# A change to a kernel

A Trainium2 kernel in Tile. Each change is traced through the code before it is run; then its result is given, and at the end why.

## The inputs

From the reference program:

~~~python
D_MODEL = 2048
BATCH = 1
SEQ = 512
DEPTH = 1
D_HGRN = D_MODEL // 2
HGRN_HEAD_DIM = 128
HGRN_HEADS = D_HGRN // HGRN_HEAD_DIM
D_POOL = D_MODEL - D_HGRN
POOL_WINDOWS = (2, 4, 8, 16)
POOL_GROUPS = len(POOL_WINDOWS)
POOL_GROUP_DIM = D_POOL // POOL_GROUPS
D_MIX = D_HGRN + D_POOL
D_IN = 4 * D_HGRN + D_POOL
D_FF = ((8 * D_MODEL // 3 + 255) // 256) * 256
CONV_WIDTH = 3
CHUNK = 64
N_MOD = 6
EPS = 1e-6
kernel_name = 'hymba_style_hgrn2_pool_hybrid'
_drawn_inputs = setup_inputs
def setup_inputs(seed: int = 0):
    key = jax.random.key(seed)
    ks = jax.random.split(key, 17)
    f32 = jnp.float32
    def nrm(k, shape, scale):
        return jax.random.normal(k, shape, f32) * scale
    def gain(k, shape):
        return 1.0 + 0.02 * jax.random.normal(k, shape, f32)
    return {
        'x': nrm(ks[0], (BATCH, SEQ, D_MODEL), 1.0),
        'c': nrm(ks[1], (BATCH, D_MODEL), 1.0),
        'ada_w': nrm(ks[2], (DEPTH, D_MODEL, N_MOD * D_MODEL), 0.5 * D_MODEL ** -0.5),
        'ada_b': nrm(ks[3], (DEPTH, N_MOD * D_MODEL), 0.01),
        'mix_norm_g': gain(ks[4], (DEPTH, D_MODEL)),
        'w_in': nrm(ks[5], (DEPTH, D_MODEL, D_IN), D_MODEL ** -0.5),
        'hgrn_lower_bounds': nrm(ks[6], (DEPTH, D_HGRN), 0.1),
        'hgrn_norm_g': gain(ks[7], (DEPTH, HGRN_HEAD_DIM)),
        'pool_w': nrm(ks[8], (DEPTH, POOL_GROUPS, POOL_GROUP_DIM, POOL_GROUP_DIM), POOL_GROUP_DIM ** -0.5),
        'pool_scale': gain(ks[9], (DEPTH, D_POOL)),
        'w_out': nrm(ks[10], (DEPTH, D_MIX, D_MODEL), D_MIX ** -0.5),
        'ffn_norm_g': gain(ks[11], (DEPTH, D_MODEL)),
        'w_up': nrm(ks[12], (DEPTH, D_MODEL, 2 * D_FF), D_MODEL ** -0.5),
        'conv_w': nrm(ks[13], (DEPTH, CONV_WIDTH, D_FF), CONV_WIDTH ** -0.5),
        'conv_b': nrm(ks[14], (DEPTH, D_FF), 0.01),
        'w_down': nrm(ks[15], (DEPTH, D_FF, D_MODEL), D_FF ** -0.5),
        'final_norm_g': gain(ks[16], (D_MODEL,)),
    }
def setup_inputs(seed=0):
    import zlib
    import numpy as np
    out = dict(_drawn_inputs(seed))
    spreads = {}
    factors = {'ada_b': 4.686,
     'mix_norm_g': 8.0,
     'hgrn_norm_g': 28.116,
     'pool_scale': 24.282,
     'ffn_norm_g': 23.299,
     'conv_b': 64.0,
     'final_norm_g': 8.374}
    for name, (base, spread) in spreads.items():
        noise = np.random.default_rng([zlib.crc32(name.encode()), seed]).standard_normal(out[name].shape)
        drawn = base * np.exp(spread * noise) if base else spread * noise
        out[name] = jnp.asarray(drawn.astype(out[name].dtype))
    for name, factor in factors.items():
        out[name] = (out[name] * factor).astype(out[name].dtype)
    return out
~~~

## The kernel

This version passes the check below. Lines that stand in the diff are not repeated here, as marked.

~~~python
# ... lines 1 to 4 stand in the diff
from concourse._compat import with_exitstack
F32 = mybir.dt.float32
F32R = mybir.dt.float32r
U8 = mybir.dt.uint8
AF = mybir.ActivationFunctionType
ALU = mybir.AluOpType
P = 128
T = 512
KT = 16
# ... lines 14 to 42 stand in the diff
        return ph.tile([P, T], F32, tag="sm", name="sm")
    cs = cp.tile([P, C_N], F32, name="cs")
    nc.sync.dma_start(cs, cst)
    mk = cp.tile([P, len(MASKED) * 256], U8, name="mk")
    ident = cs[:, C_ID:C_ID + P]
    eps = cp.tile([P, 1], F32, name="eps")
    V.memset(eps, EPS)
    ones_m = cp.tile([P, P], F32, name="ones_m")
    V.memset(ones_m, 1.0 / (P * KT))
    ones_h = cp.tile([P, P], F32, name="ones_h")
    V.memset(ones_h, 1.0 / (P * P))
    ca = [rp.tile([P, U], F32, tag="raw", name="ca") for _ in range(2)]
    for i in range(2):
# ... lines 56 to 77 stand in the diff
    V.tensor_tensor(lp, lp, lr, op=ALU.mult)
    V.tensor_tensor(lbt, lp, lp, op=ALU.subtract)
# ... lines 80 to 116 stand in the diff
        E.matmul(o, wL, mH, start=False, stop=stop)
    def rstd_of(ps):
        r = tt()
        A.activation(r, ps, AF.Ln, bias=eps)
        A.activation(r, r, AF.Exp, scale=-0.5)
        return r
    def split(src, pool=False):
        h = hp.tile([P, T], F32R, tag="hh", name="hh")
        l = hp.tile([P, T], F32R, tag="hl", name="hl")
# ... lines 126 to 418 stand in the diff
    for k in range(KT):
        t = tt()
# ... lines 421 to 463 stand in the diff
    for f in range(KT):
        (G if f % 3 == 2 else V).tensor_tensor(x1[f], x1[f], rb, op=ALU.mult)
        nc.sync.dma_start(out[f], x1[f])
def _layout(inputs):
    import numpy as np
    def ac(a):
        return np.ascontiguousarray(a)
    def cols(v):
        return v.reshape(-1, P).T
    x = ac(inputs["x"][0].T).reshape(KT, P, T)
    ada = ac(inputs["ada_w"][0].T).reshape(96, P, KT * P)
    def std(w):
        k, f = w.shape
        w = w.reshape(2, k // 2 // P, P, f // P, P).transpose(3, 0, 2, 1, 4)
        return ac(w).reshape(2 * (f // P), P, U)
    w = inputs["w_in"][0]
    seg = [w[:, i * 1024:(i + 1) * 1024] for i in range(5)]
    qf = np.stack([seg[0].reshape(2048, NH, P), seg[1].reshape(2048, NH, P)], axis=2)
# ... lines 482 to 488 stand in the diff
    w_up = std(np.stack([inputs["w_up"][0][:, :NJ * P].reshape(2048, NJ, P),
                         inputs["w_up"][0][:, NJ * P:].reshape(2048, NJ, P)], axis=2).reshape(2048, 2 * NJ * P))
    w_down = ac(inputs["w_down"][0].reshape(NJ, P, KT, P).transpose(2, 1, 0, 3)).reshape(KT, P, NJ * P)
    cw = inputs["conv_w"][0]
    t = np.arange(16)
    cst = np.concatenate([
        cols(inputs["mix_norm_g"][0]), cols(inputs["ada_b"][0]), cols(inputs["ffn_norm_g"][0]),
        cols(inputs["final_norm_g"]), cols(inputs["hgrn_lower_bounds"][0]), cols(inputs["hgrn_norm_g"][0]),
        cols(inputs["pool_scale"][0]), cols(cw[0]), cols(cw[1]), cols(cw[2]), cols(inputs["conv_b"][0]),
        np.eye(P, dtype=np.float32), np.broadcast_to((1.0 / (t + 1)).astype(np.float32), (P, 16)),
    ], axis=1)
    s = np.arange(P)[:, None]
    ms = []
    for h in MASKED:
        j = np.arange(64)[None, :]
# ... lines 504 to 510 stand in the diff
    import concourse.tile as _tile
    from concourse import mybir as _mybir
    from concourse.bass_utils import run_bass_kernel_spmd as _run
    nc = _bacc.Bacc("TRN2", target_bir_lowering=False, num_devices=1)
    arrays, args = {}, []
    for i, a in enumerate(_layout({k: _np.asarray(v) for k, v in inputs.items()})):
        arrays[f"in_{i}_dram"] = a
        args.append(nc.dram_tensor(f"in_{i}_dram", a.shape, _mybir.dt.from_np(a.dtype), kind="ExternalInput").ap())
    args.append(nc.dram_tensor("out_0_dram", (KT, P, T), F32, kind="ExternalOutput").ap())
    with _tile.TileContext(nc) as tc:
        trunk_kernel(tc, *args)
    r = _run(nc, [arrays], core_ids=[0])
    o = _np.asarray(r.results[0]["out_0_dram"])
    return _np.ascontiguousarray(o.reshape(KT * P, T).T).reshape(1, T, KT * P)
~~~

## The check

Each version is built for the chip and then run in the instruction-level simulator with its race detector on. The run must end, and the outputs must be finite and agree with the reference within bounds. A version can fail by a data race, a semaphore race, a deadlock, NaN or inf, wrong values, a read of memory that it has not written, or a refusal by the build. The simulator fills memory that was never written with NaN and refuses most reads of bytes that still belong to an earlier tile. Tile gives a tile its slot at its first write; tiles of one tag take their slots in the order in which the code first writes them, while other ready work may be reordered; a deadlock over slots is found when the kernel is built.

## Change 1, to the kernel above

~~~diff
--- before.py
+++ after.py
@@ -1,4 +1,5 @@
 from contextlib import ExitStack
+from functools import partial
 import concourse.bass as bass
 import concourse.tile as tile
 from concourse import mybir
@@ -14,29 +15,32 @@
 NH = 8
 NCH = T // P
 NJ = 44
-JCH = (9, 9, 9, 9, 8)
+JCH = (8, 8, 8, 8, 8, 4)
 TW = T + 16
 EPS = 1e-6
 LEVELS = (1, 2, 4, 8, 16, 32, 64)
 MASKED = (1, 2, 4, 8, 16)
 U = 1024
+BORD = [0, 1, 2, 3, 8, 9, 10, 11, 4, 5, 12, 13, 6, 7, 14, 15]
 C_G1, C_AB, C_G2, C_FG = 0, 16, 112, 128
 C_LB, C_NG, C_PS, C_CW, C_CB = 144, 152, 153, 161, 293
 C_ID, C_IC, C_N = 337, 465, 481
 @with_exitstack
-def trunk_kernel(ctx: ExitStack, tc: tile.TileContext, x, c, ada, w_in, pool_w, w_out, w_up, w_down, cst, msk, out):
+def trunk_kernel(ctx: ExitStack, tc: tile.TileContext, x, c, ada, w_in, w_qft, pool_w, w_out, w_up, w_down, cst, msk, out):
     nc = tc.nc
     V, A, G, E = nc.vector, nc.scalar, nc.gpsimd, nc.tensor
     cp = ctx.enter_context(tc.tile_pool(name="cp", bufs=1))
     sp = ctx.enter_context(tc.tile_pool(name="sp", bufs=1))
-    tp = ctx.enter_context(tc.tile_pool(name="tp", bufs=39))
+    tp = ctx.enter_context(tc.tile_pool(name="tp", bufs=40))
     hp = ctx.enter_context(tc.tile_pool(name="hp", bufs=16))
-    rp = ctx.enter_context(tc.tile_pool(name="rp", bufs=8))
-    wp = ctx.enter_context(tc.tile_pool(name="wp", bufs=3))
-    pm = ctx.enter_context(tc.tile_pool(name="pm", bufs=5, space=bass.MemoryType.PSUM))
-    ph = ctx.enter_context(tc.tile_pool(name="ph", bufs=3, space=bass.MemoryType.PSUM))
+    rp = ctx.enter_context(tc.tile_pool(name="rp", bufs=6))
+    wp = ctx.enter_context(tc.tile_pool(name="wp", bufs=4))
+    pm = ctx.enter_context(tc.tile_pool(name="pm", bufs=4, space=bass.MemoryType.PSUM))
+    ph = ctx.enter_context(tc.tile_pool(name="ph", bufs=4, space=bass.MemoryType.PSUM))
     def tt(dt=F32, n=T):
         return tp.tile([P, TW], dt, tag="t", name="t")[:, :n]
+    def th():
+        return sp.tile([P, 256], F32, tag="th", bufs=6, name="th")
     def mm_ps():
         return pm.tile([P, T], F32, tag="mm", name="mm")
     def sm_ps():
@@ -56,22 +60,12 @@
         nc.sync.dma_start(ca[i], c[:, i * U:(i + 1) * U].partition_broadcast(P))
     for i in range(2):
         A.activation(ca[i], ca[i], AF.Silu)
-    xs = []
-    for k in range(KT):
-        t = tt()
-        nc.sync.dma_start(t, x[k])
-        xs.append(t)
-    mf = tt(n=len(MASKED) * 64)
-    nc.sync.dma_start(mf, msk)
-    for i in range(len(MASKED)):
-        V.tensor_copy(mk[:, i * 256:(i + 1) * 256].rearrange("p (n c) -> p n c", n=NCH),
-                      mf[:, i * 64:(i + 1) * 64].unsqueeze(1).broadcast_to([P, NCH, 64]))
     lbt = cp.tile([P, NH], F32, name="lbt")
     oml = cp.tile([P, NH], F32, name="oml")
     lp = cp.tile([P, NH], F32, name="lp")
     lr = cp.tile([P, NH], F32, name="lr")
     lraw = cs[:, C_LB:C_LB + NH]
-    A.preload_act_table_set("natural_log_exp_and_others")
+    tc.keep_in_program_order(A.preload_act_table_set("natural_log_exp_and_others"))
     V.tensor_tensor(lp, lraw, lraw, op=ALU.subtract)
     A.activation(lp, lp, AF.Exp)
     V.reciprocal(lr, lp)
@@ -80,37 +74,42 @@
     V.tensor_scalar(lbt, lbt, 0.0, 1.0, ALU.max, ALU.min)
     V.tensor_scalar(oml, lbt, -1.0, 1.0, ALU.mult, ALU.add)
     mods = [cp.tile([P, KT], F32, name=f"mod{i}") for i in range(6)]
-    def ada_tile(m, k):
+    def gemv(src, vec):
         a = sp.tile([P, 2], F32, tag="acc", bufs=4, name="acc")
         for i in range(2):
             r = rp.tile([P, U], F32, tag="raw", name="raw")
-            nc.sync.dma_start(r, ada[m * KT + k][:, i * U:(i + 1) * U])
-            V.scalar_tensor_tensor(out=r, in0=r, scalar=1.0, in1=ca[i], op0=ALU.mult, op1=ALU.mult,
+            nc.sync.dma_start(r, src[:, i * U:(i + 1) * U])
+            V.scalar_tensor_tensor(out=r, in0=r, scalar=1.0, in1=vec[i], op0=ALU.mult, op1=ALU.mult,
                                    accum_out=a[:, i:i + 1])
+        return a
+    def ada_tile(m, k):
+        a = gemv(ada[m * KT + k], ca)
         b = cs[:, C_AB + m * KT + k:C_AB + m * KT + k + 1]
         V.scalar_tensor_tensor(out=mods[m][:, k:k + 1], in0=a[:, 0:1], scalar=a[:, 1:2], in1=b,
                                op0=ALU.add, op1=ALU.add)
     class Stream:
-        def __init__(self, aps, ahead=4, prep=2):
-            self.aps, self.ahead, self.prep = aps, ahead, prep
-            self.raw, self.hl, self.nr, self.np = {}, {}, 0, 0
-        def get(self, i, pool_low=False):
-            while self.nr < len(self.aps) and self.nr <= i + self.ahead:
+        def __init__(self, aps, ahead, prep):
+            self.subs = [(i, h) for i, ap in enumerate(aps) for h in range(ap.shape[-1] // T)]
+            self.aps, self.ahead, self.prep, self.eng = aps, ahead, prep, V
+            self.raw, self.hl, self.nr, self.np, self.i = {}, {}, 0, 0, -1
+        def get(self):
+            self.i += 1
+            while self.nr < len(self.aps) and self.nr <= self.subs[min(self.i + self.prep, len(self.subs) - 1)][0] + self.ahead:
                 ap = self.aps[self.nr]
                 r = rp.tile([P, U], F32, tag="raw", name="raw")
                 nc.sync.dma_start(r[:, :ap.shape[-1]], ap)
                 self.raw[self.nr] = r
                 self.nr += 1
-            while self.np < len(self.aps) and self.np <= i + self.prep:
-                n = self.aps[self.np].shape[-1]
-                r = self.raw.pop(self.np)
-                h = wp.tile([P, U], F32R, tag="wh", name="wh")
-                l = wp.tile([P, U], F32R, tag="wl", name="wl")
-                A.copy(h[:, :n], r[:, :n])
-                (G if pool_low else V).tensor_tensor(l[:, :n], r[:, :n], h[:, :n].bitcast(F32), op=ALU.subtract)
+            while self.np < len(self.subs) and self.np <= self.i + self.prep:
+                n, hf = self.subs[self.np]
+                r = self.raw[n][:, hf * T:(hf + 1) * T]
+                h = wp.tile([P, T], F32R, tag="wh", name="wh")
+                l = wp.tile([P, T], F32R, tag="wl", name="wl")
+                A.copy(h, r)
+                self.eng.tensor_tensor(l, r, h.bitcast(F32), op=ALU.subtract)
                 self.hl[self.np] = (h, l)
                 self.np += 1
-            return self.hl.pop(i)
+            return self.hl.pop(self.i)
     def mm3(o, wH, wL, mH, mL, start, stop):
         E.matmul(o, wH, mH, start=start, stop=False)
         E.matmul(o, wH, mL, start=False, stop=False)
@@ -126,293 +125,422 @@
         A.copy(h, src)
         (G if pool else V).tensor_tensor(l, src, h.bitcast(F32), op=ALU.subtract)
         return h, l
-    ssq = sm_ps()
-    for k in range(KT):
-        s = tt()
-        A.activation(s, xs[k], AF.Square)
-        E.matmul(ssq, ones_m, s, start=k == 0, stop=k == KT - 1)
-    rb = rstd_of(ssq)
-    st1 = Stream([w_in[i] for i in range(80)], ahead=1, prep=0)
-    accs = [mm_ps() for _ in range(5)] + [sm_ps() for _ in range(3)]
-    hs = []
+    def sumsq(ssa, k, t, eng):
+        if k == 0:
+            A.activation(ssa, t, AF.Square)
+        else:
+            s = tt()
+            A.activation(s, t, AF.Square)
+            eng.tensor_tensor(ssa, ssa, s, op=ALU.add)
+    units = [w_in[i] for i in range(80)] + [w_out[2 * f + i] for i in range(2) for f in range(KT)]
+    j0, ups, downs = 0, [], []
+    for jc in JCH:
+        ups.append([w_up[i] for i in range(4 * j0, 4 * (j0 + jc))])
+        downs.append([w_down[f][:, j0 * P:(j0 + jc) * P] for f in range(KT)])
+        j0 += jc
+    units += ups[0]
+    for i in range(len(JCH)):
+        if i + 1 < len(JCH):
+            units += ups[i + 1][:4]
+        units += downs[i]
+        if i + 1 < len(JCH):
+            units += ups[i + 1][4:]
+    st = Stream(units, ahead=0, prep=2)
+    accs = [mm_ps() for _ in range(4)] + [sm_ps() for _ in range(4)]
+    xs, hs = [], []
+    ssa = tt()
     for k in range(KT):
         ada_tile(1, k)
+        xt = tt()
+        nc.sync.dma_start(xt, x[k])
         a1 = sp.tile([P, 1], F32, tag="a1", bufs=4, name="a1")
         V.scalar_tensor_tensor(out=a1, in0=mods[1][:, k:k + 1], scalar=1.0, in1=cs[:, C_G1 + k:C_G1 + k + 1],
                                op0=ALU.add, op1=ALU.mult)
-        ada_tile(0, k)
-        G.tensor_tensor(xs[k], xs[k], rb, op=ALU.mult)
-        A.activation(xs[k], xs[k], AF.Identity, scale=a1, bias=mods[0][:, k:k + 1])
-        hs.append(split(xs[k]))
-        wH, wL = st1.get(k, pool_low=True)
+        sumsq(ssa, k, xt, G)
+        A.activation(xt, xt, AF.Identity, scale=a1)
+        xs.append(xt)
+        hs.append(split(xt))
         for f in range(8):
-            sl = slice(f * P, (f + 1) * P)
+            if f % 4 == 0:
+                wH, wL = st.get()
+            sl = slice((f % 4) * P, (f % 4 + 1) * P)
             mm3(accs[f], wH[:, sl], wL[:, sl], hs[k][0], hs[k][1], k == 0, k == KT - 1)
-    del xs
-    st1.ahead, st1.prep = 4, 2
-    kb = rp.tile([P, U], F32, tag="raw", name="kb")
-    G.memset(kb, 0.0)
-    kbuf = [kb[:, :T], kb[:, T:]]
+    st.ahead, st.prep, st.eng = 1, 3, G
+    mf = tt(n=len(MASKED) * 64)
+    nc.sync.dma_start(mf, msk)
+    for i in range(len(MASKED)):
+        G.tensor_copy(mk[:, i * 256:(i + 1) * 256].rearrange("p (n c) -> p n c", n=NCH),
+                      mf[:, i * 64:(i + 1) * 64].unsqueeze(1).broadcast_to([P, NCH, 64]))
+    raw_z = {}
+    for f in range(8):
+        z = tt()
+        if f == 0:
+            A.copy(z, accs[0])
+            nps = mm_ps()
+            E.matmul(nps, ones_m, ssa, start=True, stop=True)
+            rb0 = rstd_of(nps)
+            V.tensor_tensor(z, z, rb0, op=ALU.mult)
+        else:
+            V.tensor_tensor(z, accs[f], rb0, op=ALU.mult)
+        raw_z[f] = z
+    del accs
+    kb = [cp.tile([P, T], F32, name=f"kb{i}") for i in range(4)]
+    for b in kb:
+        G.memset(b, 0.0)
     qs, ks, lfs, vs, ys = {}, {}, {}, {}, {}
-    def log_sig(ps):
+    biases = cp.tile([P, KT], F32, name="biases")
+    ngs = cp.tile([P, 1], F32, name="ngs")
+    V.tensor_scalar(ngs, cs[:, C_NG:C_NG + 1], float(P) ** -0.5, None, ALU.mult)
+    def log_sig(z):
         a = tt()
-        A.activation(a, ps, AF.Abs)
+        A.activation(a, z, AF.Abs)
         A.activation(a, a, AF.Exp, scale=-1.0)
         A.activation(a, a, AF.Ln, bias=1.0)
-        V.scalar_tensor_tensor(out=a, in0=ps, scalar=0.0, in1=a, op0=ALU.min, op1=ALU.subtract)
+        V.scalar_tensor_tensor(out=a, in0=z, scalar=0.0, in1=a, op0=ALU.min, op1=ALU.subtract)
         return a
-    def silu(ps):
-        a = log_sig(ps)
+    def silu(z):
+        a = log_sig(z)
         A.activation(a, a, AF.Exp)
-        V.tensor_tensor(a, a, ps, op=ALU.mult)
+        V.tensor_tensor(a, a, z, op=ALU.mult)
         return a
-    def fin_q(hd, ps):
-        qs[hd] = silu(ps)
-    def fin_f(hd, ps):
-        m = log_sig(ps)
+    def biased(f):
+        z = raw_z.pop(f)
+        if f < KT:
+            b = BORD.index(f)
+            V.tensor_scalar(z, z, biases[:, b:b + 1], None, ALU.add)
+        return z
+    def fin_q(hd):
+        qs[hd] = silu(biased(2 * hd + (hd >= 4) * 8))
+    def fin_f(hd):
+        z = biased(2 * hd + 1 + (hd >= 4) * 8)
+        m = log_sig(z)
         kk = tt()
-        V.tensor_tensor(kk, m, ps, op=ALU.subtract)
+        V.tensor_tensor(kk, m, z, op=ALU.subtract)
         A.activation(kk, kk, AF.Exp)
         V.tensor_scalar(kk, kk, oml[:, hd:hd + 1], None, ALU.mult)
-        b = tt()
-        A.activation(b, ps, AF.Exp, scale=-1.0)
-        A.activation(b, b, AF.Ln, scale=lbt[:, hd:hd + 1], bias=1.0)
-        V.tensor_tensor(m, m, b, op=ALU.add)
+        A.activation(z, z, AF.Exp, scale=-1.0)
+        A.activation(z, z, AF.Ln, scale=lbt[:, hd:hd + 1], bias=1.0)
+        V.tensor_tensor(m, m, z, op=ALU.add)
         ks[hd], lfs[hd] = kk, m
+    def chunks(t):
+        return t.rearrange("p (n t) -> p n t", n=NCH)
     def hgrn(hd):
+        fin_q(hd)
+        yield False
+        fin_f(hd)
+        yield False
         q, kk, c_ = qs.pop(hd), ks.pop(hd), lfs.pop(hd)
-        sc = tt()
-        d = sm_ps()
-        for n in range(NCH):
-            sl = slice(n * P, (n + 1) * P)
-            E.matmul(d[:, sl], kk[:, sl], q[:, sl], start=True, stop=True)
-        idb = ident.unsqueeze(1).broadcast_to([P, NCH, P])
-        V.tensor_tensor(sc.rearrange("p (n t) -> p n t", n=NCH), d.rearrange("p (n t) -> p n t", n=NCH), idb, op=ALU.mult)
-        yield
-        for li, h in enumerate(LEVELS):
+        f0 = (hd % 4) * P
+        X = {}
+        sls = [slice(n * P, (n + 1) * P) for n in range(NCH)]
+        def vw(t, h):
+            return t.rearrange("p (b u h) -> p b u h", u=2, h=h)
+        def cw(t, h):
+            return t[:, :256].rearrange("p (b h) -> p b h", h=h)
+        def diag_pe():
+            X["d"] = d = sm_ps()
+            for sl in sls:
+                E.matmul(d[:, sl], kk[:, sl], q[:, sl], start=True, stop=True)
+        def diag_cp():
+            X["sc"] = sc = tt()
+            V.tensor_tensor(chunks(sc), chunks(X.pop("d")), ident.unsqueeze(1).broadcast_to([P, NCH, P]), op=ALU.mult)
+        def lev_vec(li):
+            h = LEVELS[li]
             nb = T // (2 * h)
-            def vw(t):
-                return t.rearrange("p (b u h) -> p b u h", u=2, h=h)
-            def cw(t):
-                return t[:, :256].rearrange("p (b h) -> p b h", h=h)
-            cv, qv, kv = vw(c_), vw(q), vw(kk)
+            cv, qv, kv = vw(c_, h), vw(q, h), vw(kk, h)
             end = cv[:, :, 0, h - 1:h].broadcast_to([P, nb, h])
-            qe = tt()
-            A.activation(cw(qe), cv[:, :, 1, :], AF.Exp)
-            V.tensor_tensor(cw(qe), cw(qe), qv[:, :, 1, :], op=ALU.mult)
+            qe = th()
+            A.activation(cw(qe, h), cv[:, :, 1, :], AF.Exp)
             if h == 1:
                 kt_ = kk
             else:
-                kt_ = kbuf[li % 2]
-                ke = tt()
-                V.tensor_tensor(cw(ke), end, cv[:, :, 0, :], op=ALU.subtract)
-                A.activation(cw(ke), cw(ke), AF.Exp)
-                V.tensor_tensor(vw(kt_)[:, :, 0, :], cw(ke), kv[:, :, 0, :], op=ALU.mult)
+                kt_ = kb[li % 4]
+                ke = th()
+                V.tensor_tensor(cw(ke, h), end, cv[:, :, 0, :], op=ALU.subtract)
+                A.activation(cw(ke, h), cw(ke, h), AF.Exp)
             V.tensor_tensor(cv[:, :, 1, :], cv[:, :, 1, :], end, op=ALU.add)
-            s = sm_ps()
+            V.tensor_tensor(cw(qe, h), cw(qe, h), qv[:, :, 1, :], op=ALU.mult)
+            if h > 1:
+                V.tensor_tensor(vw(kt_, h)[:, :, 0, :], cw(ke, h), kv[:, :, 0, :], op=ALU.mult)
+            X["l", li] = (kt_, qe)
+        def lev_pe(li):
+            kt_, qe = X.pop(("l", li))
+            X["s", li] = s = sm_ps()
             for n in range(NCH):
-                E.matmul(s[:, n * 64:(n + 1) * 64], kt_[:, n * P:(n + 1) * P], qe[:, n * 64:(n + 1) * 64],
-                         start=True, stop=True)
+                E.matmul(s[:, n * 64:(n + 1) * 64], kt_[:, sls[n]], qe[:, n * 64:(n + 1) * 64], start=True, stop=True)
+        def lev_cp(li):
+            h = LEVELS[li]
+            s, sc = X.pop(("s", li)), X["sc"]
             if h in MASKED:
-                V.copy_predicated(vw(sc)[:, :, 1, :], cw(mk[:, li * 256:(li + 1) * 256]), cw(s))
+                V.copy_predicated(vw(sc, h)[:, :, 1, :], cw(mk[:, li * 256:(li + 1) * 256], h), cw(s, h))
             else:
                 w = 2 * h
                 for b in range(P // w):
                     src = s[b * w:b * w + h, :256].rearrange("p (n b h) -> p n b h", n=NCH, h=h)[:, :, b, :]
-                    dst = sc[b * w:b * w + h].rearrange("p (n t) -> p n t", n=NCH)[:, :, b * w + h:b * w + w]
-                    A.copy(dst, src)
-            yield
-        ce = c_.rearrange("p (n t) -> p n t", n=NCH)
-        el = sp.tile([P, NCH], F32, tag="el", bufs=2, name="el")
-        A.activation(el, ce[:, :, P - 1], AF.Exp)
-        kd = tt()
-        V.tensor_tensor(kd.rearrange("p (n t) -> p n t", n=NCH), ce[:, :, P - 1:P].broadcast_to([P, NCH, P]), ce,
-                        op=ALU.subtract)
-        A.activation(kd, kd, AF.Exp)
-        V.tensor_tensor(kd, kd, kk, op=ALU.mult)
-        A.activation(c_, c_, AF.Exp)
-        V.tensor_tensor(q, q, c_, op=ALU.mult)
-        yield
-        kp = sm_ps()
-        for n in range(NCH - 1):
-            E.transpose(kp[:, n * P:(n + 1) * P], kd[:, n * P:(n + 1) * P], ident)
-        kT = tt()
-        A.copy(kT[:, :3 * P], kp[:, :3 * P])
-        v = vs[hd // 4]
-        f0 = (hd % 4) * P
-        dS = sm_ps()
-        S = tt()
-        for n in range(NCH - 1):
-            sl = slice(n * P, (n + 1) * P)
-            E.matmul(dS[:, sl], kT[:, sl], v[n][:, f0:f0 + P], start=True, stop=True)
-            if n == 0:
-                A.copy(S[:, sl], dS[:, sl])
-            else:
-                V.scalar_tensor_tensor(out=S[:, sl], in0=S[:, (n - 1) * P:n * P], scalar=el[:, n:n + 1], in1=dS[:, sl],
+                    A.copy(chunks(sc[b * w:b * w + h])[:, :, b * w + h:b * w + w], src)
+        def fin_vec():
+            ce = chunks(c_)
+            X["el"] = el = sp.tile([P, NCH], F32, tag="el", bufs=4, name="el")
+            A.activation(el, ce[:, :, P - 1], AF.Exp)
+            X["kd"] = kd = tt()
+            V.tensor_tensor(chunks(kd), ce[:, :, P - 1:P].broadcast_to([P, NCH, P]), ce, op=ALU.subtract)
+            A.activation(kd, kd, AF.Exp)
+            V.tensor_tensor(kd, kd, kk, op=ALU.mult)
+            A.activation(c_, c_, AF.Exp)
+            V.tensor_tensor(q, q, c_, op=ALU.mult)
+        def kt_pe():
+            kd = X.pop("kd")
+            X["kp"] = kp = sm_ps()
+            for n in range(NCH - 1):
+                E.transpose(kp[:, sls[n]], kd[:, sls[n]], ident)
+        def kt_cp():
+            X["kT"] = kT = tt()
+            A.copy(kT[:, :3 * P], X.pop("kp")[:, :3 * P])
+        def s_pe():
+            kT, v = X.pop("kT"), vs[hd // 4]
+            X["dS"] = dS = sm_ps()
+            for n in range(NCH - 1):
+                E.matmul(dS[:, sls[n]], kT[:, sls[n]], v[n][:, f0:f0 + P], start=True, stop=True)
+        def s_cp():
+            dS, el = X.pop("dS"), X.pop("el")
+            X["S"] = S = tt()
+            A.copy(S[:, sls[0]], dS[:, sls[0]])
+            for n in range(1, NCH - 1):
+                V.scalar_tensor_tensor(out=S[:, sls[n]], in0=S[:, sls[n - 1]], scalar=el[:, n:n + 1], in1=dS[:, sls[n]],
                                        op0=ALU.mult, op1=ALU.add)
-        yield
-        o = sm_ps()
-        for n in range(NCH):
-            sl = slice(n * P, (n + 1) * P)
-            E.matmul(o[:, sl], v[n][:, f0:f0 + P], sc[:, sl], start=True, stop=n == 0)
-            if n:
-                E.matmul(o[:, sl], S[:, (n - 1) * P:n * P], q[:, sl], start=False, stop=True)
-        sq = tt()
-        A.activation(sq, o, AF.Square)
-        nrm = sm_ps()
-        E.matmul(nrm, ones_h, sq, start=True, stop=True)
-        r = rstd_of(nrm)
-        y = tt()
-        V.scalar_tensor_tensor(out=y, in0=o, scalar=ngs, in1=r, op0=ALU.mult, op1=ALU.mult)
-        ys[hd] = y
-        yield
-    ngs = cp.tile([P, 1], F32, name="ngs")
-    V.tensor_scalar(ngs, cs[:, C_NG:C_NG + 1], float(P) ** -0.5, None, ALU.mult)
-    def fin_g(hd, ps):
-        s = silu(ps)
-        return s
+        def o_pe():
+            S, sc, v = X.pop("S"), X.pop("sc"), vs[hd // 4]
+            X["o"] = o = sm_ps()
+            for n in range(NCH):
+                E.matmul(o[:, sls[n]], v[n][:, f0:f0 + P], sc[:, sls[n]], start=True, stop=n == 0)
+                if n:
+                    E.matmul(o[:, sls[n]], S[:, sls[n - 1]], q[:, sls[n]], start=False, stop=True)
+        def o_cp():
+            o = X.pop("o")
+            X["sq"] = sq = tt()
+            A.activation(sq, o, AF.Square)
+            X["y"] = y = tt()
+            A.activation(y, o, AF.Copy, scale=ngs)
+        def n_pe():
+            X["n"] = nrm = sm_ps()
+            E.matmul(nrm, ones_h, X.pop("sq"), start=True, stop=True)
+        def n_cp():
+            y = X.pop("y")
+            V.tensor_tensor(y, y, rstd_of(X.pop("n")), op=ALU.mult)
+            ys[hd] = y
+        def nop():
+            pass
+        stages = [(nop, diag_pe, diag_cp)]
+        stages += [(partial(lev_vec, i), partial(lev_pe, i), partial(lev_cp, i)) for i in range(len(LEVELS))]
+        stages += [(fin_vec, kt_pe, kt_cp)]
+        for a, b in ((s_pe, s_cp), (o_pe, o_cp), (n_pe, n_cp)):
+            stages += [(nop, nop, nop)] * 2 + [(nop, a, b)]
+        for i in range(len(stages) + 4):
+            while i == 2 + len(LEVELS) + 4 and hd // 4 not in vs:
+                yield True
+            if i >= 4:
+                stages[i - 4][2]()
+            if 2 <= i < len(stages) + 2:
+                stages[i - 2][1]()
+            if i < len(stages):
+                stages[i][0]()
+            yield i > len(LEVELS)
     pooled = {}
-    def fin_u(ui, ps):
+    def fin_u(ui):
         w = POOLW[ui // 2]
         b = tt(n=TW)
         G.memset(b[:, 0:16], 0.0)
-        A.copy(b[:, 16:], ps)
+        bb = BORD.index(8 + ui)
+        V.tensor_scalar(b[:, 16:], raw_z.pop(8 + ui), biases[:, bb:bb + 1], None, ALU.add)
         cur, sh = b, 1
         while sh < w:
             nx = tt(n=TW)
             lo = 2 * sh - 1
             V.tensor_tensor(nx[:, lo:], cur[:, lo:], cur[:, lo - sh:TW - sh], op=ALU.add)
             cur, sh = nx, 2 * sh
-        p = tt()
-        V.scalar_tensor_tensor(out=p, in0=cur[:, 16:], scalar=1.0 / w, in1=b[:, 16:], op0=ALU.mult, op1=ALU.subtract)
-        V.tensor_tensor(p[:, :w - 1], cur[:, 16:16 + w - 1], cs[:, C_IC:C_IC + w - 1], op=ALU.mult)
-        V.tensor_tensor(p[:, :w - 1], p[:, :w - 1], b[:, 16:16 + w - 1], op=ALU.subtract)
+            if sh == 4:
+                yield
+        p = cur[:, 16:]
+        hd_ = sp.tile([P, 16], F32, tag="uh", bufs=2, name="uh")
+        V.tensor_tensor(hd_[:, :w - 1], p[:, :w - 1], cs[:, C_IC:C_IC + w - 1], op=ALU.mult)
+        V.scalar_tensor_tensor(out=p, in0=p, scalar=1.0 / w, in1=b[:, 16:], op0=ALU.mult, op1=ALU.subtract)
+        V.tensor_tensor(p[:, :w - 1], hd_[:, :w - 1], b[:, 16:16 + w - 1], op=ALU.subtract)
         h, l = tt(F32R), tt(F32R)
         A.copy(h, p)
         V.tensor_tensor(l, p, h.bitcast(F32), op=ALU.subtract)
         pooled[ui] = (h, l)
+        yield
     POOLW = (2, 4, 8, 16)
-    def pool_mm(gi):
-        r = rp.tile([P, U], F32, tag="raw", name="raw")
-        nc.sync.dma_start(r[:, :512], pool_w[gi])
-        h, l = tt(F32R), tt(F32R)
-        A.copy(h, r[:, :512])
-        V.tensor_tensor(l, r[:, :512], h.bitcast(F32), op=ALU.subtract)
-        yield
-        for e in range(2):
-            o = mm_ps()
+    def pool_all():
+        for gi in range(4):
             for k in range(2):
-                sl = slice(k * 256 + e * P, k * 256 + (e + 1) * P)
-                mm3(o, h[:, sl], l[:, sl], *pooled[2 * gi + k], k == 0, k == 1)
-            y = tt()
-            i = 2 * gi + e
-            V.tensor_scalar(y, o, cs[:, C_PS + i:C_PS + i + 1], None, ALU.mult)
-            ys[NH + i] = y
-        yield
+                yield from fin_u(2 * gi + k)
+            r = rp.tile([P, U], F32, tag="raw", name="raw")
+            nc.sync.dma_start(r[:, :T], pool_w[gi])
+            h, l = tt(F32R), tt(F32R)
+            A.copy(h, r[:, :T])
+            V.tensor_tensor(l, r[:, :T], h.bitcast(F32), op=ALU.subtract)
+            yield
+            yield
+            os = []
+            for e in range(2):
+                o = mm_ps()
+                for k in range(2):
+                    sl = slice(k * 256 + e * P, k * 256 + (e + 1) * P)
+                    mm3(o, h[:, sl], l[:, sl], *pooled[2 * gi + k], k == 0, k == 1)
+                os.append(o)
+            yield
+            for e in range(2):
+                y = tt()
+                i = 2 * gi + e
+                A.activation(y, os[e], AF.Copy, scale=cs[:, C_PS + i:C_PS + i + 1])
+                ys[NH + i] = y
+            yield
     bg = []
     def pump(n=1):
         for _ in range(n):
-            while bg:
-                try:
-                    next(bg[0])
+            i = 0
+            while i < len(bg):
+                r = next(bg[i], None)
+                if r is None:
+                    bg.pop(i)
+                elif r:
+                    i += 1
+                else:
                     break
-                except StopIteration:
-                    bg.pop(0)
-    for f in range(8):
-        (fin_q if f % 2 == 0 else fin_f)(f // 2, accs[f])
-    del accs
-    adaq = [(2, k) for k in range(KT)] + [(4, k) for k in range(KT)] + [(3, k) for k in range(KT)] + [(5, k) for k in range(KT)]
+    pq = []
+    def pump_pool():
+        while pq:
+            try:
+                next(pq[0])
+                break
+            except StopIteration:
+                pq.pop(0)
+    def bias_all():
+        sb = []
+        for i in range(2):
+            r = rp.tile([P, U], F32, tag="raw", name="sb")
+            for hf in range(2):
+                ps = sm_ps()
+                for k in range(4):
+                    m = mods[0][:, i * 8 + hf * 4 + k:i * 8 + hf * 4 + k + 1]
+                    E.matmul(ps[:, k * P:(k + 1) * P], m.broadcast_to([P, P]), ident, start=True, stop=True)
+                A.copy(r[:, hf * T:(hf + 1) * T], ps)
+            sb.append(r)
+        yield
+        for f in range(KT):
+            a = gemv(w_qft[f], sb)
+            V.tensor_tensor(biases[:, f:f + 1], a[:, 0:1], a[:, 1:2], op=ALU.add)
+            yield
+    def std_tile(srcs, o, side=None):
+        n = len(srcs)
+        for k in range(n):
+            if k % 4 == 0:
+                wH, wL = st.get()
+            sl = slice((k % 4) * P, (k % 4 + 1) * P)
+            mm3(o, wH[:, sl], wL[:, sl], srcs[k][0], srcs[k][1], k == 0, k == n - 1)
+            if side is not None and k % 4 == 3:
+                side()
+    for k in range(KT):
+        G.tensor_tensor(xs[k], xs[k], rb0, op=ALU.mult)
+    adaq = [(0, k) for k in range(KT)]
+    def mk_side(pumps=0.0, adas=0.0, bgs=0.0, pools=0.0):
+        acc = [0.0, 0.0, 0.0, 0.0]
+        def f():
+            for i, (r, fn) in enumerate(((pumps, pump), (adas, ada_next), (bgs, lambda: next(bgen, None)), (pools, pump_pool))):
+                acc[i] += r
+                while acc[i] >= 1:
+                    acc[i] -= 1
+                    fn()
+        return f
     def ada_next():
         if adaq:
             ada_tile(*adaq.pop(0))
-    un = 16
-    def std_tile(st, un, srcs, o, npu):
-        nk = 0
-        for u in range(2):
-            wH, wL = st.get(un + u)
-            for j in range(npu[u]):
-                sl = slice(j * P, (j + 1) * P)
-                mm3(o, wH[:, sl], wL[:, sl], srcs[nk][0], srcs[nk][1], nk == 0, nk == len(srcs) - 1)
-                nk += 1
-    def proj_i(g):
-        nonlocal un
-        o = [mm_ps() for _ in range(NCH)]
-        for u in range(8):
-            wH, wL = st1.get(un)
-            un += 1
-            for kk in range(2):
-                k = 2 * u + kk
-                sl = slice(kk * 512, (kk + 1) * 512)
-                for n in range(NCH):
-                    ts = slice(n * P, (n + 1) * P)
-                    hH, hL = hs[k]
-                    E.matmul(o[n], hH[:, ts], wH[:, sl], start=k == 0, stop=False)
-                    E.matmul(o[n], hH[:, ts], wL[:, sl], start=False, stop=False)
-                    E.matmul(o[n], hL[:, ts], wH[:, sl], start=False, stop=k == KT - 1)
-            pump()
-            if u % 4 == 3:
-                ada_next()
+    sd = mk_side(adas=0.5)
+    for f in range(8, 16):
+        o = mm_ps()
+        std_tile(hs, o, side=sd)
+        z = tt()
+        V.tensor_tensor(z, o, rb0, op=ALU.mult)
+        raw_z[f] = z
+    hs = []
+    for k in range(KT):
+        A.activation(xs[k], xs[k], AF.Identity, bias=mods[0][:, k:k + 1])
+        hs.append(split(xs[k]))
+    del xs
+    adaq += [(m, k) for m in (2, 4, 3, 5) for k in range(KT)]
+    bgen = bias_all()
+    next(bgen)
+    def proj_i(g, side):
+        o = [mm_ps() for _ in range(3)] + [sm_ps()]
+        for k in range(KT):
+            wH, wL = st.get()
+            hH, hL = hs[k]
+            for n in range(NCH):
+                ts = slice(n * P, (n + 1) * P)
+                E.matmul(o[n], hH[:, ts], wH, start=k == 0, stop=False)
+                E.matmul(o[n], hH[:, ts], wL, start=False, stop=False)
+                E.matmul(o[n], hL[:, ts], wH, start=False, stop=k == KT - 1)
+            side()
         vs[g] = []
         for n in range(NCH):
             t = tt()
             A.copy(t, o[n])
             vs[g].append(t)
-    def proj(fin, i):
-        nonlocal un
+    bg += [hgrn(hd) for hd in range(4)]
+    proj_i(0, mk_side(pumps=0.5, bgs=0.5))
+    pq += [pool_all()]
+    sd = mk_side(pumps=0.75, adas=0.25, bgs=0.5, pools=0.5)
+    for f in range(8, 16):
         o = mm_ps()
-        std_tile(st1, un, hs, o, (8, 8))
-        un += 2
-        r = fin(i, o)
-        pump(3)
-        ada_next()
-        return r
-    proj_i(0)
-    for hd in range(4):
-        bg.append(hgrn(hd))
-    for hd in range(4, 8):
-        proj(fin_q, hd)
-        proj(fin_f, hd)
-    proj_i(1)
-    for hd in range(4, 8):
-        bg.append(hgrn(hd))
-    for ui in range(8):
-        proj(fin_u, ui)
-        if ui % 2 == 1:
-            bg.insert(0, pool_mm(ui // 2))
+        std_tile(hs, o, side=sd)
+        z = tt()
+        A.copy(z, o)
+        raw_z[f + 8] = z
+        if f % 2:
+            bg.append(hgrn(f // 2))
+    proj_i(1, mk_side(pumps=0.75, adas=0.5, pools=0.5))
+    gs = []
+    sd = mk_side(pumps=1, adas=0.5, pools=0.5)
     for hd in range(8):
-        s = proj(fin_g, hd)
-        while hd not in ys:
-            pump()
-        V.tensor_tensor(ys[hd], ys[hd], s, op=ALU.mult)
-    while bg:
-        pump()
-    hs = [None] * KT
-    korder = list(range(NH, KT)) + list(range(NH))
-    hs = [split(ys.pop(k)) for k in korder]
-    st2 = Stream([w_out[i] for i in range(32)])
+        o = mm_ps()
+        std_tile(hs, o, side=sd)
+        gs.append(silu(o))
+    while pq:
+        pump_pool()
     x1 = []
-    ssa = tt()
-    def sumsq(k, t):
-        if k == 0:
-            A.activation(ssa, t, AF.Square)
-        else:
-            s = tt()
-            A.activation(s, t, AF.Square)
-            V.tensor_tensor(ssa, ssa, s, op=ALU.add)
+    hs = [split(ys.pop(k)) for k in range(NH, 2 * NH)]
+    sd = mk_side(pumps=1, adas=0.25)
+    def gate_y():
+        for hd in range(8):
+            if hd in ys and gs[hd] is not None:
+                V.tensor_tensor(ys[hd], ys[hd], gs[hd], op=ALU.mult)
+                gs[hd] = None
     for f in range(KT):
         xr = tt()
         nc.sync.dma_start(xr, x[f])
         o = mm_ps()
-        std_tile(st2, 2 * f, hs, o, (8, 8))
+        std_tile(hs, o, side=sd)
         V.scalar_tensor_tensor(out=xr, in0=o, scalar=mods[2][:, f:f + 1], in1=xr, op0=ALU.mult, op1=ALU.add)
         x1.append(xr)
-        sumsq(f, xr)
+        gate_y()
+    while bg:
+        pump()
+        gate_y()
+    hs = [split(ys.pop(k)) for k in range(NH)]
+    sd = mk_side(adas=0.5)
+    ssa = tt()
+    for f in range(KT):
+        o = mm_ps()
+        std_tile(hs, o, side=sd)
+        V.scalar_tensor_tensor(out=x1[f], in0=o, scalar=mods[2][:, f:f + 1], in1=x1[f], op0=ALU.mult, op1=ALU.add)
+        sumsq(ssa, f, x1[f], G)
+    while len(adaq) > KT:
         ada_next()
-        ada_next()
+    st.eng = V
     ps = sm_ps()
     E.matmul(ps, ones_m, ssa, start=True, stop=True)
     rb = rstd_of(ps)
-    st3 = Stream([w_up[i] for i in range(4 * NJ)])
     a2 = cp.tile([P, KT], F32, name="a2")
     V.scalar_tensor_tensor(out=a2, in0=mods[4], scalar=1.0, in1=cs[:, C_G2:C_G2 + KT], op0=ALU.add, op1=ALU.mult)
     hs = []
@@ -421,43 +549,42 @@
         V.scalar_tensor_tensor(out=t, in0=x1[k], scalar=a2[:, k:k + 1], in1=rb, op0=ALU.mult, op1=ALU.mult)
         A.activation(t, t, AF.Identity, bias=mods[3][:, k:k + 1])
         hs.append(split(t))
-    wd, j0 = [], 0
-    for jc in JCH:
-        hb = (jc + 1) // 2
-        for f in range(KT):
-            wd += [w_down[f][:, j0 * P:(j0 + hb) * P], w_down[f][:, (j0 + hb) * P:(j0 + jc) * P]]
-        j0 += jc
-    st4 = Stream(wd)
-    un3 = un4 = 0
-    j = -1
-    for cch, jc in enumerate(JCH):
-        acts = []
-        for _ in range(jc):
+    ssa = tt()
+    def up_tile(j):
+        oa, ov = mm_ps(), mm_ps()
+        std_tile(hs, oa)
+        std_tile(hs, ov)
+        t = tt()
+        w0, w1, w2 = (cs[:, C_CW + i * NJ + j:C_CW + i * NJ + j + 1] for i in range(3))
+        A.activation(t, oa, AF.Identity, scale=w2, bias=cs[:, C_CB + j:C_CB + j + 1])
+        V.scalar_tensor_tensor(out=t[:, 1:], in0=oa[:, :T - 1], scalar=w1, in1=t[:, 1:], op0=ALU.mult, op1=ALU.add)
+        V.scalar_tensor_tensor(out=t[:, 2:], in0=oa[:, :T - 2], scalar=w0, in1=t[:, 2:], op0=ALU.mult, op1=ALU.add)
+        A.activation(t, t, AF.Silu)
+        V.tensor_tensor(t, t, ov, op=ALU.mult)
+        h, l = tt(F32R), tt(F32R)
+        A.copy(h, t)
+        V.tensor_tensor(l, t, h.bitcast(F32), op=ALU.subtract)
+        ada_next()
+        return h, l
+    acts, j = [], 0
+    last = len(JCH) - 1
+    for i, jc in enumerate(JCH):
+        while len(acts) < jc:
+            acts.append(up_tile(j))
             j += 1
-            oa, ov = mm_ps(), mm_ps()
-            std_tile(st3, un3, hs, oa, (8, 8))
-            std_tile(st3, un3 + 2, hs, ov, (8, 8))
-            un3 += 4
-            t = tt()
-            w0, w1, w2 = (cs[:, C_CW + i * NJ + j:C_CW + i * NJ + j + 1] for i in range(3))
-            A.activation(t, oa, AF.Identity, scale=w2, bias=cs[:, C_CB + j:C_CB + j + 1])
-            V.scalar_tensor_tensor(out=t[:, 1:], in0=oa[:, :T - 1], scalar=w1, in1=t[:, 1:], op0=ALU.mult, op1=ALU.add)
-            V.scalar_tensor_tensor(out=t[:, 2:], in0=oa[:, :T - 2], scalar=w0, in1=t[:, 2:], op0=ALU.mult, op1=ALU.add)
-            A.activation(t, t, AF.Silu)
-            V.tensor_tensor(t, t, ov, op=ALU.mult)
-            h, l = tt(F32R), tt(F32R)
-            A.copy(h, t)
-            V.tensor_tensor(l, t, h.bitcast(F32), op=ALU.subtract)
-            acts.append((h, l))
-            ada_next()
+        nxt = []
+        if i < last:
+            nxt.append(up_tile(j))
+            j += 1
         for f in range(KT):
             o = mm_ps()
-            std_tile(st4, un4, acts, o, ((jc + 1) // 2, jc // 2))
-            un4 += 2
+            std_tile(acts, o)
             V.scalar_tensor_tensor(out=x1[f], in0=o, scalar=mods[5][:, f:f + 1], in1=x1[f], op0=ALU.mult, op1=ALU.add)
-            if cch == len(JCH) - 1:
-                sumsq(f, x1[f])
+            if i == last:
+                sumsq(ssa, f, x1[f], V)
                 A.activation(x1[f], x1[f], AF.Copy, scale=cs[:, C_FG + f:C_FG + f + 1])
+        acts = nxt
+    tc.keep_in_program_order(A.preload_act_table_set("natural_log_exp_and_others"))
     ps = sm_ps()
     E.matmul(ps, ones_m, ssa, start=True, stop=True)
     rb = rstd_of(ps)
@@ -482,7 +609,10 @@
     first = qf[:, :4].reshape(KT, P, U)
     second = std(qf[:, 4:].reshape(2048, U))
     wi = ac(seg[2].reshape(8, 2, P, 2, 512).transpose(3, 0, 2, 1, 4)).reshape(16, P, U)
-    w_in = np.concatenate([first, wi[:8], second, wi[8:], std(seg[4]), std(seg[3])], axis=0)
+    u = seg[4]
+    w_in = np.concatenate([first, std(u), wi[:8], second, wi[8:], std(seg[3])], axis=0)
+    qfu = np.concatenate([qf[:, :4].reshape(2048, 8, P), u.reshape(2048, 8, P)], axis=1)[:, BORD]
+    w_qft = ac(qfu.transpose(1, 2, 0))
     pool_w = ac(inputs["pool_w"][0].reshape(4, 2, P, 256).transpose(0, 2, 1, 3)).reshape(4, P, 512)
     wo = inputs["w_out"][0]
     w_out = std(np.concatenate([wo[1024:], wo[:1024]], axis=0))
@@ -504,7 +634,7 @@
         tpos = (j // h) * 2 * h + h + j % h
         ms.append(((s // (2 * h) == tpos // (2 * h)) & (s % (2 * h) < h)).astype(np.float32))
     msk = np.concatenate(ms, axis=1)
-    return [x, ac(inputs["c"]), ada, ac(w_in), pool_w, w_out, w_up, w_down, ac(cst), ac(msk)]
+    return [x, ac(inputs["c"]), ada, ac(w_in), w_qft, pool_w, w_out, w_up, w_down, ac(cst), ac(msk)]
 def kernel(**inputs):
     import numpy as _np
     import concourse.bacc as _bacc
~~~

### Trace

1. The diff, hunk by hunk.
   - Constants: `JCH` becomes 8,8,8,8,8,4 (sum 44). `BORD` and the input `w_qft` are new.
   - Pools: tag `t` 39 to 40, `raw` 8 to 6, `wh`/`wl` 3 to 4 at half width, PSUM `mm` 5 to 4 and `sm` 3 to 4. New tags are `th`, `uh` and, later, four `kb` tiles.
   - The early `x` and mask loads move. The table preload gets an order hint.
   - `ada_tile` now uses `gemv`. `Stream` serves 512-wide half units in one sequence.
   - The first projection takes x times gain without shift. Outputs are scaled by `rb0` into `raw_z`. The shift returns through a new tile `biases`.
   - `hgrn` becomes a staged generator, and pooling becomes `pool_all`. `mk_side` interleaves `pump`, `ada_next`, `bgen` and `pump_pool`.
   - The output projection is split into two halves, and `up_tile` is pulled one ahead.
   - `_layout` reorders `w_in` and builds `w_qft`.

2. Space, in bytes per partition. `t` takes 40*2112 = 84480, `hh`/`hl` 2*16*2048 = 65536, `raw` 6*4096 = 24576, `wh`/`wl` 8*2048 = 16384, `th` 6144 and `kb` 8192. `cs` takes 1924, `mk` 1280, the two ones tiles 1024, and `mods` 384. Small tiles with 32-byte rounding come to under 1 KiB. The sum is about 210.8 thousand against about 208 KiB, which the Trainium skill's SBUF page gives as usable. It fits, with about 2 KiB left. PSUM is 4 + 4 = 8 banks, which is exactly full.

3. Stream indices. `accs` uses `get` twice per k, so i = 0..31 covers units 0..15. The u projection makes 8 tiles of 4 gets, i = 32..63, units 16..31. `w_in` is now `first` (16 units), `std(u)` (16), `wi[:8]`, `second`, `wi[8:]`, `std(seg[3])`: 16+16+8+16+8+16 = 80. `proj_i(0)` then starts at i = 64, unit 32, which is `wi[0]`. The order agrees.

4. Could the `raw` tag lock? `ca` holds two of six slots, and `sb` two more while the bias gemvs run. With `ahead=1, prep=3`, a get at odd i, for example i = 65, has prepared sub 68 (first half of unit 34) and loaded unit 35. Units 34 and 35 are live, so all six are held when `gemv` asks for a seventh. Unit 34 is released by the split of sub 69. That split stands later in the code but needs only a `wh`/`wl` slot, which the matmuls of i = 65 free, and no gemv result. Other ready work may move ahead of the blocked write, so this is a stall and not a cycle.

5. Tag `t` at its early peak: `xs` 16, `raw_z` 16 and `rb0`, or 33, plus a temporary. This is under 40. `hh`/`hl` has 16 slots for 16 `hs`; the second set is written after the last read of the first. In the first drain, `nps = mm_ps()` needs one of four `mm` banks; `A.copy(z, accs[0])` frees it beforehand without needing `rb0`. That closes the possible loop.

6. Level buffers. `kt_ = kb[li % 4]` serves li = 1 and li = 5 from one buffer, so at h = 32 the u = 1 columns hold old finite values. They become output partitions of `s` outside the source rows. The copies take `s[b * w:b * w + h, ...]` only, and masked levels take only masked rows. The stale columns do not reach `sc`.

7. The column mapping of `biases`. `qfu` joins 8 q/f columns and 8 u columns and is indexed by `BORD`, so `w_qft[b]` is column `BORD[b]` with shape (128, 2048). Readers use `BORD.index(f)`. For f = 0, b = 0; for f = 1, b = 1; for u 0, f = 8, b = 4. The mapping is right. Who writes each column before its reader?

8. The writer. `bias_all` builds `sb`, then meets `yield` before `for f in range(KT)`. The code runs `bgen = bias_all()` and `next(bgen)` once. That call ends at the first `yield`: `sb` is written, no gemv has run, and no column of `biases` is written. `biases = cp.tile([P, KT], F32, name="biases")` has no memset.

9. The reader. `bg += [hgrn(hd) for hd in range(4)]`, then `proj_i(0, mk_side(pumps=0.5, bgs=0.5))`. In `f()` the tuple order is `(pumps, pump), (adas, ada_next), (bgs, ...), (pools, pump_pool)`.
   - k = 0: the pump count is 0.5 and the bgs count is 0.5, so nothing runs.
   - k = 1: the pump count reaches 1.0 first. `pump` calls `next(bg[0], None)`, and `hgrn(0)` begins with `fin_q(hd)`. That calls `biased(0)`, which emits `V.tensor_scalar(z, z, biases[:, b:b + 1], None, ALU.add)` with b = 0. Only after this does bgs reach its lambda, which emits the gemv for f = 0 and `V.tensor_tensor(biases[:, 0:1], ...)`.
   - k = 3: `pump` runs `fin_f(0)`, which reads column 1. The gemv of f = 1 follows in the same call.

   Both reads precede their writes in the code.

10. Could Tile put the write first? Its dependences follow the order of the trace: the read comes first, so the later write is ordered behind it as a write after read. Nothing makes the read wait for a value produced later. Does an earlier pump or `bgen` step shift the count? The earlier side object was `mk_side(adas=0.5)`, with no pumps and no bgs, and `bg` was empty until the line above. Each `mk_side` starts with a fresh `acc`. The suspicion stands.

11. The consequence. At k = 1 no column of `biases` has any earlier write, so the tile has not even had its first write. The read is of memory never written, and it feeds q of head 0 through `log_sig`. If it were let through, the fill NaN would go into `qs[0]` and on to the outputs.

12. The remaining places, briefly.
    - For head 1, `fin_q(1)` comes only after the many stages of head 0, by which time more columns are written, so it is not at the same risk.
    - `hgrn` guards `vs` with `while ... hd // 4 not in vs: yield True`.
    - `up_tile` takes four 8-block gets per tile. The order of `units`, with `ups[i+1][:4]` before `downs[i]`, matches one `up_tile` ahead.
    - `sumsq(..., G)` operates on SBUF tiles only, which is legal since the Trainium skill's PSUM page bars GpSimd from PSUM alone.

13. Weighing. The early read of `biases[:, 0:1]` is fixed by trace order and holds on every schedule; the `raw` pressure is only a stall. The forecast is a read of never-written memory as the first failure. A NaN report is the next most likely name for the same fault, and a refusal at build because the tile has no slot yet is less likely.

Verdict before the run: it reads memory that it has not written, or goes out of bounds (chance of passing: 4 in 100).

### Result

The version read memory that it had not written, or went out of bounds.

~~~text
RuntimeError: Attempt to read data for sbuf tensor biases_1030 (id: 250) accessed memory that's uninitialized
~~~

## Trying a fix

Steps 8 to 10 found this fault: `biases_1030` in the message is the tile `biases`, read by `fin_q(0)` before its gemv. The repair must write each column first; putting bgs ahead of pumps in `mk_side` does so at k = 1 and k = 3, keeping the interleaving.

~~~diff
--- before.py
+++ after.py
@@ -448,5 +448,5 @@
         acc = [0.0, 0.0, 0.0, 0.0]
         def f():
-            for i, (r, fn) in enumerate(((pumps, pump), (adas, ada_next), (bgs, lambda: next(bgen, None)), (pools, pump_pool))):
+            for i, (r, fn) in enumerate(((bgs, lambda: next(bgen, None)), (pumps, pump), (adas, ada_next), (pools, pump_pool))):
                 acc[i] += r
                 while acc[i] >= 1:
~~~

Columns 0 and 1 now precede their readers. `proj_i(0)` writes columns 0 to 7, and the next 16 side calls write 8 to 15. `hgrn(1)` starts at pump 11, `hgrn(2)` at pump 21 (side call 18), and the first four pool units read columns 4 to 7, so all later reads are covered. No tile is added; the gemvs need no result of a pump. Wrong values hidden by the early stop remain the main risk. Chance of passing: 88 in 100.

The patched version passed the check.

The pass confirms that the early read is gone; the patched version was not run on a chip. The patch cures the fault: each gemv now stands ahead of its reader, with the same rates and interleaving, so no overlap written into the change is given up. What stays is a margin held by counts alone. Columns 0 and 1 are each written only just before `fin_q(0)` and `fin_f(0)` read them, in the same side call, and nothing in `hgrn` or `fin_u` would make them wait if the rates changed.

## Why change 1 failed

The rule is in the code and the message: each bias column must be written earlier in the trace than its reader, because a write traced later is ordered behind the read. Before the change the shift entered through `A.activation(xs[k], xs[k], AF.Identity, scale=a1, bias=mods[0][:, k:k + 1])`, which stands after `ada_tile(0, k)` in the same loop pass, so no such column existed. A chip would be harmed too (not run): the code would add whatever SBUF held instead of the shift's projection.

The trace in hindsight. The forecast was right. Steps 8 and 9 decided it, and step 10 closed the escape by reordering. Step 12 is false in "`up_tile` takes four 8-block gets per tile": `std_tile` over 16 sources calls `st.get()` four times for 4 blocks each, and `up_tile` calls it twice, so eight 4-block gets over four units. Its claim for head 1 holds: head 0 gives ten `False` yields first, so head 1 starts at the eleventh pump, with nine columns written in the failing version and ten in the patched version. The result settles the doubt of step 13: the build did not refuse the unwritten tile, and the checker reported an uninitialized read, not NaN. The space and slot counts of steps 2, 4 and 5 recount correctly.

To carry over. When a change moves a producer and its consumer into separately pumped generators, count the trips of each from its first call, in the order the pump calls them, and check that every column is written in the trace before its first read.
